# A change to a kernel

A Trainium2 kernel in Tile. Each change is traced through the code before it is run; then its result is given, and at the end why.

## The inputs

From the reference program:

~~~python
D_MODEL = 2048
BATCH = 1
SEQ = 512
DEPTH = 1
A_HEADS = 16
A_KV_HEADS = 4
A_HEAD_DIM = 64
A_GROUP = A_HEADS // A_KV_HEADS
WINDOW = 128
A_BLOCK = 128
A_Q_WIDTH = A_HEADS * A_HEAD_DIM
A_KV_WIDTH = A_KV_HEADS * A_HEAD_DIM
N_BUCKETS = 32
MAX_DISTANCE = 128
B_HEADS = 4
B_KEY_DIM = 128
B_VAL_DIM = 256
B_QK_WIDTH = B_HEADS * B_KEY_DIM
B_V_WIDTH = B_HEADS * B_VAL_DIM
B_GATE_RANK = 16
B_GATE_TAU = 16.0
B_CHUNK = 64
D_FF = -(-(8 * D_MODEL) // (3 * 256)) * 256
EPS = 1e-6
NEG_INF = -1e30
IN_SPLITS = (A_Q_WIDTH, A_KV_WIDTH, A_KV_WIDTH,
             B_QK_WIDTH, B_QK_WIDTH, B_V_WIDTH, B_GATE_RANK, B_V_WIDTH,
             D_MODEL, D_MODEL)
IN_WIDTH = sum(IN_SPLITS)
kernel_name = "hybrid_swa_sink_gla_gated_merge"
_drawn_inputs = setup_inputs
def setup_inputs(seed: int = 0) -> dict:
    key = jax.random.key(seed)
    ks = jax.random.split(key, 20)
    L = DEPTH
    def w(k, shape, fan_in):
        return jax.random.normal(k, shape, jnp.float32) * (fan_in ** -0.5)
    def gain(k, shape):
        return 1.0 + 0.02 * jax.random.normal(k, shape, jnp.float32)
    return {
        "x": jax.random.normal(ks[0], (BATCH, SEQ, D_MODEL), jnp.float32),
        "norm_mix_g": gain(ks[1], (L, D_MODEL)),
        "w_in": w(ks[2], (L, D_MODEL, IN_WIDTH), D_MODEL),
        "sinks": 0.5 * jax.random.normal(ks[3], (L, A_HEADS), jnp.float32),
        "rel_bias": 0.5 * jax.random.normal(ks[4], (N_BUCKETS, A_HEADS), jnp.float32),
        "w_gate_up": w(ks[5], (L, B_GATE_RANK, B_QK_WIDTH), B_GATE_RANK),
        "b_gate": 0.1 * jax.random.normal(ks[6], (L, B_QK_WIDTH), jnp.float32),
        "gla_norm_g": gain(ks[7], (L, B_VAL_DIM)),
        "w_proj_a": w(ks[8], (L, A_Q_WIDTH, D_MODEL), A_Q_WIDTH),
        "w_proj_b": w(ks[9], (L, B_V_WIDTH, D_MODEL), B_V_WIDTH),
        "w_out": w(ks[10], (L, D_MODEL, D_MODEL), D_MODEL),
        "norm_ffn_g": gain(ks[11], (L, D_MODEL)),
        "w_ffn_gate": w(ks[12], (L, D_MODEL, D_FF), D_MODEL),
        "w_ffn_up": w(ks[13], (L, D_MODEL, D_FF), D_MODEL),
        "w_ffn_down": w(ks[14], (L, D_FF, D_MODEL), D_FF),
        "norm_final_g": gain(ks[15], (D_MODEL,)),
    }
def setup_inputs(seed=0):
    import zlib
    import numpy as np
    out = dict(_drawn_inputs(seed))
    spreads = {}
    factors = {'norm_mix_g': 3.677,
     'sinks': 64.0,
     'b_gate': 3.666,
     'gla_norm_g': 8.0,
     'norm_ffn_g': 12.559,
     'norm_final_g': 7.537}
    for name, (base, spread) in spreads.items():
        noise = np.random.default_rng([zlib.crc32(name.encode()), seed]).standard_normal(out[name].shape)
        drawn = base * np.exp(spread * noise) if base else spread * noise
        out[name] = __import__('jax').numpy.asarray(drawn.astype(out[name].dtype))
    for name, factor in factors.items():
        out[name] = (out[name] * factor).astype(out[name].dtype)
    return out
~~~

## The kernel

This version passes the check below. Parts that the changes do not touch are left out, as marked.

~~~python
# ... lines 1 to 5 stand in the diff
from concourse import mybir
from concourse.masks import make_identity
from concourse._compat import with_exitstack
F32 = mybir.dt.float32
F32R = mybir.dt.float32r
U8 = mybir.dt.uint8
AF = mybir.ActivationFunctionType
ALU = mybir.AluOpType
AX = mybir.AxisListType
P = 128
D = 2048
T = 512
KD = D // P
NT = T // P
A_HEADS, A_KV, HD = 16, 4, 64
WINDOW = 128
N_BUCKETS, MAX_DISTANCE = 32, 128
B_HEADS, DK, DV, CHUNK = 4, 128, 256, 64
NCH = T // CHUNK
RANK = 16
TAU = 16.0
FF = 5632
NB = FF // T
EPS = 1e-6
NEG_INF = -1e30
QA0 = 0
KA0 = QA0 + A_HEADS * HD
VA0 = KA0 + A_KV * HD
QB0 = VA0 + A_KV * HD
KB0 = QB0 + B_HEADS * DK
VB0 = KB0 + B_HEADS * DK
GL0 = VB0 + B_HEADS * DV
OG0 = GL0 + RANK
# ... lines 39 to 45 stand in the diff
    outside = np.full((A_HEADS, TLEN), NEG_INF, np.float32)
    for t in range(TLEN):
        dist = 255 - t
        if 0 <= dist < WINDOW:
            if dist < max_exact:
                bucket = dist
            else:
                bucket = max_exact + int(
                    math.log(dist / max_exact)
                    / math.log(MAX_DISTANCE / max_exact)
                    * (N_BUCKETS - max_exact)
                )
                bucket = min(bucket, N_BUCKETS - 1)
            onehot[bucket, t] = 1.0
# ... lines 60 to 94 stand in the diff
    DRAM = bass.MemoryType.DRAM
    const = ctx.enter_context(tc.tile_pool(name="const", bufs=1))
    wpool = ctx.enter_context(tc.tile_pool(name="wpool", bufs=2))
    tpool = ctx.enter_context(tc.tile_pool(name="tpool", bufs=N_SLOTS))
    small = ctx.enter_context(tc.tile_pool(name="small", bufs=4))
    psm = ctx.enter_context(tc.tile_pool(name="psm", bufs=4, space=PSUM))
    psa = ctx.enter_context(tc.tile_pool(name="psa", bufs=4, space=PSUM))
    dram = ctx.enter_context(tc.tile_pool(name="dram", bufs=1, space=DRAM))
    def slot(name, dtype=F32):
        return tpool.tile([P, T], dtype, tag="t", name=name)
    def mm_bank(name):
# ... lines 106 to 154 stand in the diff
        nc.vector.tensor_scalar(
            out=ms, in0=ssq, scalar1=1.0 / n, scalar2=EPS, op0=ALU.mult, op1=ALU.add
        )
# ... lines 158 to 175 stand in the diff
                rhs=ones[:, 0:1],
# ... lines 177 to 244 stand in the diff
    nc.sync.dma_start(rbt, rel_bias)
    outm = slot("outm")
    nc.sync.dma_start(outm[0:A_HEADS, 0:TLEN], outside)
    ps_rb = aux_bank("ps_rb")
    nc.tensor.matmul(
        ps_rb[0:A_HEADS, 0:TLEN], lhsT=rbt, rhs=oh[0:N_BUCKETS, 0:TLEN], start=True, stop=True
    )
    by_dist = slot("by_dist")
    nc.vector.tensor_tensor(
        out=by_dist[0:A_HEADS, 0:TLEN],
# ... lines 255 to 263 left out
    for m in range(2):
        kf = slot(f"kf_{m}")
        nc.vector.tensor_tensor(out=kf, in0=kv_banks[m], in1=rb1, op=ALU.mult)
        for half in range(2):
            g = 2 * m + half
            rows = slice(half * HD, (half + 1) * HD)
# ... lines 270 to 278 left out
    for m in range(2):
        vf = slot(f"vf_{m}")
        nc.vector.tensor_tensor(out=vf, in0=kv_banks[2 + m], in1=rb1, op=ALU.mult)
        bank = aux_bank(f"ps_v_{m}")
# ... lines 283 to 286 left out
        for n in range(NT):
            src = bank[:, n * P : (n + 1) * P].rearrange("p (g d) -> p g d", g=2)
            hi = vst[n][:, 2 * m : 2 * m + 2, 0, :]
            nc.scalar.copy(hi, src)
            nc.vector.tensor_tensor(
                out=vst[n][:, 2 * m : 2 * m + 2, 1, :],
                in0=src,
                in1=hi.bitcast(F32),
# ... lines 295 to 301 stand in the diff
        mx = small.tile([P, 4], F32, tag="mx", name=f"mx_{g}_{n}")
        den = small.tile([P, 4], F32, tag="den", name=f"den_{g}_{n}")
        ss = []
        for hp in range(2):
            ps = aux_bank(f"ps_s_{g}_{n}_{hp}").rearrange("p (h k) -> p h k", h=2)
            for hh in range(2):
                q = qs[2 * hp + hh][:, n * P : (n + 1) * P]
                nc.tensor.matmul(ps[:, hh, 0:nk], lhsT=q, rhs=kh[g][:, keys], start=True, stop=False)
                nc.tensor.matmul(ps[:, hh, 0:nk], lhsT=q, rhs=kl[g][:, keys], start=False, stop=True)
# ... lines 311 to 324 left out
        nc.scalar.activation(es, es, AF.Exp)
        for h in range(4):
            s = ss[h // 2][:, h % 2, 0:nk]
            nc.scalar.activation(
                s, s, AF.Exp, bias=nmx[:, h : h + 1], accum_out=den[:, h : h + 1]
            )
        rden = small.tile([P, 4], F32, tag="rden", name=f"rden_{g}_{n}")
        nc.vector.tensor_tensor(out=den, in0=den, in1=es, op=ALU.add)
        nc.vector.reciprocal(rden, den)
# ... lines 334 to 339 stand in the diff
            for h in range(4):
                nc.tensor.transpose(
                    out=bank[:, h * P : (h + 1) * P],
                    in_=ss[h // 2][:, h % 2, kb * P : (kb + 1) * P],
                    identity=ident,
                )
            ph = slot(f"ph_{g}_{n}_{kb}", F32R)
            pl = slot(f"pl_{g}_{n}_{kb}", F32R)
            split(ph, pl, bank)
            pTs.append((ph, pl))
        po = aux_bank(f"ps_o_{g}_{n}")
        for i, (ph, pl) in enumerate(pTs):
            v = vst[n - len(pTs) + 1 + i][:, g, :, :].rearrange("p s d -> p (s d)")
            nc.tensor.matmul(po, lhsT=v, rhs=ph, start=(i == 0), stop=False)
            nc.tensor.matmul(po, lhsT=v, rhs=pl, start=False, stop=(i == len(pTs) - 1))
        part = slot(f"part_{g}_{n}")
        nc.scalar.copy(part[0:HD], po[HD:P])
        for h in range(4):
            nc.vector.tensor_tensor(
                out=oA[2 * g + h // 2][(h % 2) * HD : (h % 2 + 1) * HD, n * P : (n + 1) * P],
                in0=po[0:HD, h * P : (h + 1) * P],
# ... lines 361 to 366 stand in the diff
            b = slot(f"bias_{g}_{hp}").rearrange("p (h k) -> p h k", h=2)
            h0 = 4 * g + 2 * hp
            src = bass.AP(
                bias_d.tensor,
                bias_d.offset + h0 * P * TLEN + (P - 1),
                [[TLEN - 1, P], [P * TLEN, 2], [1, 2 * P]],
# ... lines 373 to 379 stand in the diff
            nc.vector.tensor_tensor(out=qf, in0=banks[m], in1=rb1, op=ALU.mult)
            for half in range(2):
                rows = slice(half * HD, (half + 1) * HD)
                other = slice((1 - half) * HD, (2 - half) * HD)
                q = slot(f"q_{g}_{m}_{half}", F32R)
                nc.scalar.activation(q[rows], qf[rows], AF.Copy, scale=HD**-0.5)
                nc.vector.scalar_tensor_tensor(
                    out=q[other],
                    in0=qf[rows],
                    scalar=HD**-0.5,
                    in1=q[rows].bitcast(F32),
                    op0=ALU.mult,
                    op1=ALU.subtract,
# ... lines 393 to 469 stand in the diff
        az = slot(f"az_{h}")
        nc.scalar.activation(az, ps_z, AF.Abs, bias=bcol)
        nc.scalar.activation(az, az, AF.Exp, scale=-1.0)
        nc.scalar.activation(az, az, AF.Ln, bias=1.0)
        lg = slot(f"lg_{h}")
        nc.vector.tensor_scalar(
            out=lg, in0=ps_z, scalar1=bcol, scalar2=0.0, op0=ALU.add, op1=ALU.min
        )
        nc.vector.tensor_tensor(out=lg, in0=lg, in1=az, op=ALU.subtract)
        b = slot(f"b_{h}")
# ... lines 480 to 564 stand in the diff
            s2 = slot(f"obsq_{h}_{m}")
            nc.scalar.activation(s2, o, AF.Square)
            if sq is None:
# ... lines 568 to 594 stand in the diff
            hs.append(slot(f"{name}h_{i}", F32R))
# ... lines 596 to 639 stand in the diff
                in0=hT,
                scalar=gcol,
                in1=zh[m].bitcast(F32),
                op0=ALU.mult,
                op1=ALU.subtract,
            )
            if m == 0:
                nc.scalar.activation(hsq, hT, AF.Square)
            else:
# ... lines 649 to 681 stand in the diff
                fh.append(slot(f"fh_{blk}_{pair}_{m}", F32R))
# ... lines 683 to 761 stand in the diff
~~~

## The check

Each version is built for the chip and then run in the instruction-level simulator with its race detector on. The run must end, and the outputs must be finite and agree with the reference within bounds. A version can fail by a data race, a semaphore race, a deadlock, NaN or inf, wrong values, a read of memory that it has not written, or a refusal by the build. The simulator fills memory that was never written with NaN and refuses most reads of bytes that still belong to an earlier tile. Tile gives a tile its slot at its first write; tiles of one tag take their slots in the order in which the code first writes them, while other ready work may be reordered; a deadlock over slots is found when the kernel is built.

## Change 1, to the kernel above

~~~diff
--- before.py
+++ after.py
@@ -1,5 +1,6 @@
 import math
 from contextlib import ExitStack
+from functools import partial
 import numpy as np
 import concourse.bass as bass
 import concourse.tile as tile
@@ -39,7 +40,8 @@
 GA0 = OG0 + B_HEADS * DV
 GB0 = GA0 + D
 TLEN = 383
-N_SLOTS = 70
+N_SLOTS = 69
+CW = 2048
 def shape_constants():
     max_exact = N_BUCKETS // 2
     onehot = np.zeros((N_BUCKETS, TLEN), np.float32)
@@ -60,35 +62,68 @@
             outside[:, t] = 0.0
     s = np.arange(P)[:, None]
     c = np.arange(T)[None, :] % P
-    causal = ((s // CHUNK == c // CHUNK) & (s <= c)).astype(np.float32)
+    seen = ((s // CHUNK == c // CHUNK) & (s <= c)) | (s // CHUNK < c // CHUNK)
     carry = np.ones((P, T), np.float32)
     carry[:, ::CHUNK] = 0.0
-    return {"onehot": onehot, "outside": outside, "causal": causal, "carry": carry}
+    return {"onehot": onehot, "outside": outside, "seen": seen.astype(np.float32), "carry": carry}
+def weight_pieces(w_in, w_proj_a, w_proj_b, w_out, w_ffn_gate, w_ffn_up, w_ffn_down):
+    pieces = []
+    def cut(w, r0, c0, nk, cols):
+        block = w[r0 : r0 + nk * P, c0 : c0 + cols].reshape(nk, P, cols)
+        pieces.append(block.transpose(1, 0, 2).reshape(P, CW))
+    def pair(w, c0):
+        for r0 in range(0, w.shape[0], 8 * P):
+            cut(w, r0, c0, 8, 2 * P)
+    def wide(w, c0):
+        for r0 in range(0, w.shape[0], T):
+            cut(w, r0, c0, 4, T)
+    wide(w_in, KA0)
+    for g in range(A_KV):
+        pair(w_in, QA0 + g * 2 * P)
+    for c in range(2):
+        wide(w_in, VB0 + c * T)
+        pair(w_in, QB0 + c * 2 * P)
+        pair(w_in, KB0 + c * 2 * P)
+        for h in (2 * c, 2 * c + 1):
+            pair(w_in, OG0 + h * DV)
+    for gate, w in ((GA0, w_proj_a), (GB0, w_proj_b)):
+        for m0 in range(0, KD, 2):
+            pair(w_in, gate + m0 * P)
+            pair(w, m0 * P)
+    for m0 in range(0, KD, 2):
+        pair(w_out, m0 * P)
+    def up(blk):
+        for c0 in (blk * T, blk * T + 2 * P):
+            pair(w_ffn_gate, c0)
+            pair(w_ffn_up, c0)
+    up(0)
+    for blk in range(NB):
+        if blk + 1 < NB:
+            up(blk + 1)
+        for _ in range(2 if blk == NB - 1 else 1):
+            for dq in range(4):
+                cut(w_ffn_down, blk * T, dq * T, 4, T)
+    return np.stack(pieces)
 @with_exitstack
 def hybrid_layer(
     ctx: ExitStack,
     tc: tile.TileContext,
-    x: bass.AP,
-    norm_mix_g: bass.AP,
-    w_in: bass.AP,
+    xT: bass.AP,
+    g_mix: bass.AP,
+    pieces: bass.AP,
+    w_low: bass.AP,
     sinks: bass.AP,
     rel_bias: bass.AP,
     w_gate_up: bass.AP,
     b_gate: bass.AP,
     gla_norm_g: bass.AP,
-    w_proj_a: bass.AP,
-    w_proj_b: bass.AP,
-    w_out: bass.AP,
-    norm_ffn_g: bass.AP,
-    w_ffn_gate: bass.AP,
-    w_ffn_up: bass.AP,
-    w_ffn_down: bass.AP,
-    norm_final_g: bass.AP,
+    g_ffn: bass.AP,
+    g_final: bass.AP,
     onehot: bass.AP,
     outside: bass.AP,
-    causal: bass.AP,
+    seen: bass.AP,
     carry: bass.AP,
-    out: bass.AP,
+    outT: bass.AP,
 ):
     nc = tc.nc
     PSUM = bass.MemoryType.PSUM
@@ -106,49 +141,58 @@
         return psm.tile([P, T], F32, tag="mm", name=name)
     def aux_bank(name):
         return psa.tile([P, T], F32, tag="aux", name=name)
+    def const_from(src, name):
+        t = const.tile(list(src.shape), F32, name=name)
+        nc.sync.dma_start(t, src)
+        return t
+    g_mix_sb = const_from(g_mix, "g_mix_sb")
     ident = const.tile([P, P], F32, name="ident")
     make_identity(nc, ident)
     ones = const.tile([P, P], F32, name="ones")
     nc.vector.memset(ones, 1.0)
     halves = const.tile([P, 4], F32, name="halves")
     nc.vector.memset(halves, -0.5)
-    g_mix = const.tile([P, KD], F32, name="g_mix")
-    with nc.allow_non_contiguous_dma(reason="a gain per partition"):
-        nc.sync.dma_start(g_mix, norm_mix_g[0].rearrange("(k p) -> p k", p=P))
+    mA_d = dram.tile([KD, P, T], F32, name="mA_d")
+    bias_d = dram.tile([A_HEADS, P, TLEN], F32, name="bias_d")
     def split(dst_hi, dst_lo, src):
         nc.scalar.copy(dst_hi, src)
         nc.vector.tensor_tensor(out=dst_lo, in0=src, in1=dst_hi.bitcast(F32), op=ALU.subtract)
-    def load_w(src, ko, cols, name):
-        wf = wpool.tile([P, ko, cols], F32, tag="wf", name=f"wf_{name}")
-        nc.sync.dma_start(wf, src.rearrange("(k p) c -> p k c", p=P))
-        wh = wpool.tile([P, ko, cols], F32R, tag="wh", name=f"wh_{name}")
-        wl = wpool.tile([P, ko, cols], F32R, tag="wl", name=f"wl_{name}")
-        split(wh, wl, wf)
-        return wh, wl
+    n_pieces = pieces.shape[0]
+    ahead = []
+    def load_piece(i):
+        wf = wpool.tile([P, CW], F32, tag="wf", name=f"wf_{i}")
+        wh = wpool.tile([P, CW], F32R, tag="wh", name=f"wh_{i}")
+        wl = wpool.tile([P, CW], F32R, tag="wl", name=f"wl_{i}")
+        if i:
+            nc.sync.dma_start(wf, pieces[i])
+            split(wh, wl, wf)
+        ahead.append((wf, wh, wl))
+    taken = [0]
+    side = []
+    def next_piece(cols, steps=1):
+        i = taken[0]
+        taken[0] += 1
+        if i + 1 < n_pieces:
+            load_piece(i + 1)
+        _, wh, wl = ahead[i]
+        for _ in range(steps):
+            if side:
+                side.pop(0)()
+        return (t.rearrange("p (k c) -> p k c", c=cols) for t in (wh, wl))
     def mm3(ps, ah, al, bh, bl, first, last):
         nc.tensor.matmul(ps, lhsT=ah, rhs=bh, start=first, stop=False)
         nc.tensor.matmul(ps, lhsT=ah, rhs=bl, start=False, stop=False)
         nc.tensor.matmul(ps, lhsT=al, rhs=bh, start=False, stop=last)
-    def project(w, col, rows, rh, rl, name, width=2):
-        nk = rows // P
-        per = 2048 // (P * width)
-        banks = [mm_bank(f"ps_{name}_{m}") for m in range(width)]
-        for k0 in range(0, nk, per):
-            wh, wl = load_w(
-                w[k0 * P : (k0 + per) * P, col : col + P * width], per, P * width, f"{name}_{k0}"
-            )
-            for m in range(width):
-                for j in range(per):
+    def project(rh, rl, name):
+        nk = len(rh)
+        banks = [mm_bank(f"ps_{name}_{m}") for m in range(2)]
+        for k0 in range(0, nk, 8):
+            wh, wl = next_piece(2 * P)
+            for m in range(2):
+                cols = slice(m * P, (m + 1) * P)
+                for j in range(8):
                     k = k0 + j
-                    mm3(
-                        banks[m],
-                        wh[:, j, m * P : (m + 1) * P],
-                        wl[:, j, m * P : (m + 1) * P],
-                        rh[k],
-                        rl[k],
-                        k == 0,
-                        k == nk - 1,
-                    )
+                    mm3(banks[m], wh[:, j, cols], wl[:, j, cols], rh[k], rl[k], k == 0, k == nk - 1)
         return banks
     def inv_rms(ssq, n, name, cols=4):
         ms = small.tile([P, cols], F32, tag="ms", name=f"ms_{name}")
@@ -158,18 +202,18 @@
         r = small.tile([P, cols], F32, tag="rstd", name=f"rstd_{name}")
         nc.gpsimd.tensor_tensor(out=r, in0=ms, in1=halves[:, :cols], op=ALU.pow)
         return r
-    def across(r, name):
+    def across(r, name, cols=4):
         bank = aux_bank(f"ps_b_{name}")
-        for tt in range(NT):
+        for tt in range(cols):
             diag = small.tile([P, P], F32, tag="diag", name=f"diag_{name}_{tt}")
             nc.vector.tensor_scalar_mul(diag, ident, r[:, tt : tt + 1])
             nc.tensor.matmul(
                 bank[:, tt * P : (tt + 1) * P], lhsT=ones, rhs=diag, start=True, stop=True
             )
         return bank
-    def token_sums(sq, name):
+    def token_sums(sq, name, cols=4):
         bank = aux_bank(f"ps_s_{name}")
-        for tt in range(NT):
+        for tt in range(cols):
             nc.tensor.matmul(
                 bank[:, tt : tt + 1],
                 lhsT=sq[:, tt * P : (tt + 1) * P],
@@ -177,68 +221,54 @@
                 start=True,
                 stop=True,
             )
-        return bank[:, 0:NT]
-    xT_d = dram.tile([KD, P, T], F32, name="xT_d")
-    mA_d = dram.tile([KD, P, T], F32, name="mA_d")
-    h_d = dram.tile([T, D], F32, name="h_d")
-    bias_d = dram.tile([A_HEADS, P, TLEN], F32, name="bias_d")
-    uh = [None] * KD
-    ul = [None] * KD
-    ssq = const.tile([P, NT, NT], F32, name="ssq")
+        return bank[:, 0:cols]
+    uh, ul = [], []
+    ssq = const.tile([P, T], F32, name="ssq")
     kv_banks = [mm_bank(f"ps_kv_{m}") for m in range(4)]
+    load_piece(0)
     for c in range(4):
-        xa = []
-        for tt in range(NT):
-            xt = slot(f"x_{c}_{tt}")
-            nc.sync.dma_start(xt, x[0, tt * P : (tt + 1) * P, c * T : (c + 1) * T])
-            xa.append(xt)
-        wh, wl = load_w(w_in[0, c * T : (c + 1) * T, KA0 : KA0 + T], 4, T, f"kv_{c}")
+        if c:
+            wh, wl = next_piece(T)
         for j in range(4):
             k = 4 * c + j
-            bank = aux_bank(f"ps_x_{k}")
-            for tt in range(NT):
-                nc.tensor.transpose(
-                    out=bank[:, tt * P : (tt + 1) * P],
-                    in_=xa[tt][:, j * P : (j + 1) * P],
-                    identity=ident,
-                )
-            uh[k] = slot(f"uh_{k}", F32R)
-            ul[k] = slot(f"ul_{k}", F32R)
-            nc.scalar.activation(uh[k], bank, AF.Copy, scale=g_mix[:, k : k + 1])
+            xt = slot(f"x_{k}")
+            nc.sync.dma_start(xt, xT[k])
+            if c == 0:
+                piece = slice(j * T, (j + 1) * T)
+                wf0, wh0, wl0 = (t[:, piece] for t in ahead[0])
+                nc.sync.dma_start(wf0, pieces[0][:, piece])
+                split(wh0, wl0, wf0)
+            uh.append(slot(f"uh_{k}", F32R))
+            ul.append(slot(f"ul_{k}", F32R))
+            gcol = g_mix_sb[:, k : k + 1]
+            nc.scalar.activation(uh[k], xt, AF.Copy, scale=gcol)
             nc.vector.scalar_tensor_tensor(
                 out=ul[k],
-                in0=bank,
-                scalar=g_mix[:, k : k + 1],
+                in0=xt,
+                scalar=gcol,
                 in1=uh[k].bitcast(F32),
                 op0=ALU.mult,
                 op1=ALU.subtract,
             )
-            xT = slot(f"xT_{k}")
-            nc.scalar.copy(xT, bank)
-            nc.sync.dma_start(xT_d[k], xT)
-        for tt in range(NT):
-            sq = slot(f"xsq_{c}_{tt}")
-            nc.scalar.activation(sq, xa[tt], AF.Square, accum_out=ssq[:, tt, c : c + 1])
+            if k == 0:
+                nc.scalar.activation(ssq, xt, AF.Square)
+            else:
+                sq = slot(f"xsq_{k}")
+                nc.scalar.activation(sq, xt, AF.Square)
+                nc.vector.tensor_tensor(out=ssq, in0=ssq, in1=sq, op=ALU.add)
+        if c == 0:
+            wh, wl = next_piece(T)
         for j in range(4):
             k = 4 * c + j
             for m in range(4):
-                mm3(
-                    kv_banks[m],
-                    wh[:, j, m * P : (m + 1) * P],
-                    wl[:, j, m * P : (m + 1) * P],
-                    uh[k],
-                    ul[k],
-                    k == 0,
-                    k == KD - 1,
-                )
-    ssum = small.tile([P, NT], F32, tag="ssum", name="ssum")
-    nc.vector.tensor_reduce(out=ssum, in_=ssq, axis=AX.X, op=ALU.add)
+                cols = slice(m * P, (m + 1) * P)
+                mm3(kv_banks[m], wh[:, j, cols], wl[:, j, cols], uh[k], ul[k], k == 0, k == KD - 1)
     rstd1 = const.tile([P, NT], F32, name="rstd1")
-    nc.vector.tensor_copy(rstd1, inv_rms(ssum, D, "mix"))
+    nc.vector.tensor_copy(rstd1, inv_rms(token_sums(ssq, "mix"), D, "mix"))
     rb1 = const.tile([P, T], F32, name="rb1")
     nc.vector.tensor_copy(rb1, across(rstd1, "mix"))
     sink_b = const.tile([P, A_HEADS], F32, name="sink_b")
-    nc.sync.dma_start(sink_b, sinks[0:1, :].to_broadcast([P, A_HEADS]))
+    nc.sync.dma_start(sink_b, sinks.to_broadcast([P, A_HEADS]))
     oh = slot("oh")
     nc.sync.dma_start(oh[0:N_BUCKETS, 0:TLEN], onehot)
     rbt = small.tile([N_BUCKETS, A_HEADS], F32, tag="rbt", name="rbt", bufs=1)
@@ -295,7 +325,7 @@
                 op=ALU.subtract,
             )
     oA = [slot(f"oA_{j}") for j in range(A_HEADS // 2)]
-    def attention_block(g, n, qs, bias):
+    def attention_weights(g, n, qs, bias, held):
         lo = 0 if n else P
         keys = slice((n - 1) * P if n else 0, (n + 1) * P)
         nk = 2 * P - lo
@@ -334,6 +364,10 @@
         for h in range(4):
             s = ss[h // 2][:, h % 2, 0:nk]
             nc.vector.tensor_scalar_mul(s, s, rden[:, h : h + 1])
+        held[g, n] = ss
+    def attention_values(g, n, held):
+        ss = held.pop((g, n))
+        nk = 2 * P if n else P
         pTs = []
         for kb in range(nk // P):
             bank = aux_bank(f"ps_pT_{g}_{n}_{kb}")
@@ -361,6 +395,7 @@
                 in1=part[0:HD, h * P : (h + 1) * P],
                 op=ALU.add,
             )
+    held = {}
     for g in range(A_KV):
         bias = []
         for hp in range(2):
@@ -373,7 +408,7 @@
             )
             nc.sync.dma_start(b, src)
             bias.append(b)
-        banks = project(w_in[0], QA0 + g * 4 * HD, D, uh, ul, f"qa{g}")
+        banks = project(uh, ul, f"qa{g}")
         qs = []
         for m in range(2):
             qf = slot(f"qf_{g}_{m}")
@@ -393,77 +428,67 @@
                 )
                 qs.append(q)
         for n in range(NT):
-            attention_block(g, n, qs, bias)
-    carry_sb = const.tile([P, T], F32, name="carry_sb")
-    nc.sync.dma_start(carry_sb, carry)
-    causal_sb = const.tile([P, T], U8, name="causal_sb")
-    causal_f = slot("causal_f")
-    nc.sync.dma_start(causal_f, causal)
-    nc.vector.tensor_copy(causal_sb, causal_f)
-    bg = const.tile([P, B_HEADS], F32, name="bg")
-    gla_g = const.tile([P, 2], F32, name="gla_g")
-    with nc.allow_non_contiguous_dma(reason="a value per partition"):
-        nc.sync.dma_start(bg, b_gate[0].rearrange("(h p) -> p h", p=P))
-        nc.sync.dma_start(gla_g, gla_norm_g[0].rearrange("(v p) -> p v", p=P))
+            side.append(partial(attention_weights, g, n, qs, bias, held))
+            if n:
+                side.append(partial(attention_values, g, n - 1, held))
+        side.append(partial(attention_values, g, NT - 1, held))
+    carry_sb = const_from(carry, "carry_sb")
+    seen_sb = const.tile([P, T], U8, name="seen_sb")
+    seen_f = slot("seen_f")
+    nc.sync.dma_start(seen_f, seen)
+    nc.vector.tensor_copy(seen_sb, seen_f)
+    bg = const_from(b_gate, "bg")
+    gla_g = const_from(gla_norm_g, "gla_g")
     wgu = const.tile([2 * RANK, B_HEADS * DK], F32, name="wgu")
-    nc.sync.dma_start(wgu[0:RANK], w_gate_up[0])
-    nc.sync.dma_start(wgu[RANK : 2 * RANK], w_gate_up[0])
+    nc.sync.dma_start(wgu[0:RANK], w_gate_up)
+    nc.sync.dma_start(wgu[RANK : 2 * RANK], w_gate_up)
     wg = small.tile([P, KD, RANK], F32, tag="wg", name="wg", bufs=1)
-    nc.sync.dma_start(wg, w_in[0, :, GL0 : GL0 + RANK].rearrange("(k p) c -> p k c", p=P))
-    wgs = wpool.tile([P, KD, P], F32R, tag="wh", name="wgs")
-    nc.gpsimd.memset(wgs.bitcast(F32), 0.0)
-    nc.scalar.copy(wgs[:, :, 0:RANK], wg)
-    nc.vector.tensor_tensor(
-        out=wgs[:, :, RANK : 2 * RANK],
-        in0=wg,
-        in1=wgs[:, :, 0:RANK].bitcast(F32),
-        op=ALU.subtract,
-    )
-    ps_gl = mm_bank("ps_gl")
-    for k in range(KD):
-        nc.tensor.matmul(ps_gl, lhsT=wgs[:, k, :], rhs=uh[k], start=(k == 0), stop=False)
-        nc.tensor.matmul(ps_gl, lhsT=wgs[:, k, :], rhs=ul[k], start=False, stop=(k == KD - 1))
+    nc.sync.dma_start(wg, w_low)
     glow = const.tile([2 * RANK, T], F32, name="glow")
-    nc.vector.tensor_tensor(out=glow, in0=ps_gl[0 : 2 * RANK], in1=rb1[0 : 2 * RANK], op=ALU.mult)
+    def low_rank():
+        wgs = wpool.tile([P, KD, P], F32R, tag="wh", name="wgs")
+        nc.gpsimd.memset(wgs.bitcast(F32), 0.0)
+        nc.scalar.copy(wgs[:, :, 0:RANK], wg)
+        nc.vector.tensor_tensor(
+            out=wgs[:, :, RANK : 2 * RANK],
+            in0=wg,
+            in1=wgs[:, :, 0:RANK].bitcast(F32),
+            op=ALU.subtract,
+        )
+        ps_gl = mm_bank("ps_gl")
+        for k in range(KD):
+            nc.tensor.matmul(ps_gl, lhsT=wgs[:, k, :], rhs=uh[k], start=(k == 0), stop=False)
+            nc.tensor.matmul(ps_gl, lhsT=wgs[:, k, :], rhs=ul[k], start=False, stop=(k == KD - 1))
+        nc.vector.tensor_tensor(
+            out=glow, in0=ps_gl[0 : 2 * RANK], in1=rb1[0 : 2 * RANK], op=ALU.mult
+        )
     def gla_values(c):
         banks = [mm_bank(f"ps_vb_{c}_{tt}") for tt in range(NT)]
-        for q in range(4):
-            col = VB0 + c * T
-            wh, wl = load_w(w_in[0, q * T : (q + 1) * T, col : col + T], 4, T, f"vb{c}_{q}")
+        for k0 in range(0, KD, 4):
+            wh, wl = next_piece(T)
             for j in range(4):
-                k = 4 * q + j
+                k = k0 + j
                 for tt in range(NT):
-                    mm3(
-                        banks[tt],
-                        uh[k][:, tt * P : (tt + 1) * P],
-                        ul[k][:, tt * P : (tt + 1) * P],
-                        wh[:, j, :],
-                        wl[:, j, :],
-                        k == 0,
-                        k == KD - 1,
-                    )
+                    cols = slice(tt * P, (tt + 1) * P)
+                    mm3(banks[tt], uh[k][:, cols], ul[k][:, cols], wh[:, j, :], wl[:, j, :], k == 0, k == KD - 1)
         vs = []
         for tt in range(NT):
             v = slot(f"vb_{c}_{tt}")
             nc.scalar.activation(v, banks[tt], AF.Copy, scale=rstd1[:, tt : tt + 1])
             vs.append(v)
         return vs
-    oB = []
-    def gla_head(h, qbank, kbank, obanks, vs):
-        q = slot(f"qb_{h}")
-        nc.vector.tensor_tensor(out=q, in0=qbank, in1=rb1, op=ALU.mult)
-        k = slot(f"kb_{h}")
-        nc.vector.tensor_tensor(out=k, in0=kbank, in1=rb1, op=ALU.mult)
-        og = []
-        for m in range(2):
-            o = slot(f"og_{h}_{m}")
-            nc.vector.tensor_tensor(out=o, in0=obanks[m], in1=rb1, op=ALU.mult)
-            e = slot(f"oge_{h}_{m}")
-            nc.scalar.activation(e, o, AF.Exp, scale=-1.0)
-            nc.vector.tensor_scalar_add(e, e, 1.0)
-            nc.vector.reciprocal(e, e)
-            nc.vector.tensor_tensor(out=o, in0=o, in1=e, op=ALU.mult)
-            og.append(o)
+    def scaled(banks, name):
+        got = []
+        for m, bank in enumerate(banks):
+            t = slot(f"{name}_{m}")
+            nc.vector.tensor_tensor(out=t, in0=bank, in1=rb1, op=ALU.mult)
+            got.append(t)
+        return got
+    oB = [None] * (2 * B_HEADS)
+    pairs = [slice(p * P, (p + 1) * P) for p in range(NT)]
+    def chunked(t):
+        return t.rearrange("p (n c) -> p n c", c=CHUNK)
+    def gla_gate(h, q, k, st):
         ps_z = aux_bank(f"ps_z_{h}")
         nc.tensor.matmul(ps_z, lhsT=wgu[:, h * DK : (h + 1) * DK], rhs=glow, start=True, stop=True)
         bcol = bg[:, h : h + 1]
@@ -480,85 +505,112 @@
         nc.vector.tensor_tensor_scan(
             out=b, data0=carry_sb, data1=lg, initial=0.0, op0=ALU.mult, op1=ALU.add
         )
-        bv = b.rearrange("p (n c) -> p n c", c=CHUNK)
-        rest = slot(f"rest_{h}")
+        bv = chunked(b)
+        ks = slot(f"ks_{h}")
         nc.vector.tensor_tensor(
-            out=rest.rearrange("p (n c) -> p n c", c=CHUNK),
+            out=chunked(ks),
             in0=bv[:, :, CHUNK - 1 : CHUNK].to_broadcast([P, NCH, CHUNK]),
             in1=bv,
             op=ALU.subtract,
         )
         decay = small.tile([P, NCH], F32, tag="decay", name=f"decay_{h}")
         nc.scalar.activation(decay, bv[:, :, CHUNK - 1], AF.Exp, scale=1.0 / TAU)
+        dv = decay.rearrange("p (n c) -> p n c", c=2)
+        into = small.tile([P, NT, 2], F32, tag="into", name=f"into_{h}")
+        outof = small.tile([P, NT, 2], F32, tag="outof", name=f"outof_{h}")
+        whole = small.tile([P, NT], F32, tag="whole", name=f"whole_{h}")
+        nc.gpsimd.memset(into, 1.0)
+        nc.gpsimd.memset(outof, 1.0)
+        nc.vector.tensor_copy(into[:, :, 1], dv[:, :, 0])
+        nc.vector.tensor_copy(outof[:, :, 0], dv[:, :, 1])
+        nc.vector.tensor_tensor(out=whole, in0=dv[:, :, 0], in1=dv[:, :, 1], op=ALU.mult)
         eb = slot(f"eb_{h}")
         nc.scalar.activation(eb, b, AF.Exp, scale=1.0 / TAU)
         nc.scalar.activation(b, b, AF.Exp, scale=-1.0 / TAU)
-        nc.scalar.activation(rest, rest, AF.Exp, scale=1.0 / TAU)
+        nc.scalar.activation(ks, ks, AF.Exp, scale=1.0 / TAU)
         nc.vector.scalar_tensor_tensor(
             out=q, in0=q, scalar=DK**-0.5, in1=eb, op0=ALU.mult, op1=ALU.mult
         )
         nc.vector.tensor_tensor(out=b, in0=b, in1=k, op=ALU.mult)
-        nc.vector.tensor_tensor(out=rest, in0=rest, in1=k, op=ALU.mult)
-        ps_k = aux_bank(f"ps_ks_{h}")
-        for tt in range(NT):
-            cols = slice(tt * P, (tt + 1) * P)
-            nc.tensor.transpose(out=ps_k[:, cols], in_=rest[:, cols], identity=ident)
-        ks = slot(f"ks_{h}")
-        nc.scalar.copy(ks, ps_k)
+        nc.vector.tensor_tensor(out=ks, in0=ks, in1=k, op=ALU.mult)
+        q2, ks2 = eb, lg
+        for to, of, by in ((q2, q, into), (ks2, ks, outof)):
+            nc.vector.tensor_tensor(
+                out=chunked(to),
+                in0=chunked(of),
+                in1=by.rearrange("p a (b o) -> p (a b) o", o=1).to_broadcast([P, NCH, CHUNK]),
+                op=ALU.mult,
+            )
+        st.update(q=q, kd=b, ks=ks, q2=q2, ks2=ks2, whole=whole)
+    def gla_scores(h, st):
         ps_t = aux_bank(f"ps_att_{h}")
-        for tt in range(NT):
-            cols = slice(tt * P, (tt + 1) * P)
-            nc.tensor.matmul(ps_t[:, cols], lhsT=b[:, cols], rhs=q[:, cols], start=True, stop=True)
+        for cols in pairs:
+            nc.tensor.matmul(
+                ps_t[:, cols], lhsT=st["kd"][:, cols], rhs=st["q"][:, cols], start=True, stop=True
+            )
+        for p in range(NT):
+            first = slice(p * P, p * P + CHUNK)
+            second = slice(p * P + CHUNK, (p + 1) * P)
+            nc.tensor.matmul(
+                ps_t[0:CHUNK, second],
+                lhsT=st["ks"][:, first],
+                rhs=st["q"][:, second],
+                start=True,
+                stop=True,
+            )
         att = slot(f"att_{h}")
         nc.gpsimd.memset(att, 0.0)
-        nc.vector.copy_predicated(att, causal_sb, ps_t)
-        vcol = (h % 2) * DV
+        nc.vector.copy_predicated(att, seen_sb, ps_t)
+        ps_k = aux_bank(f"ps_ks_{h}")
+        for cols in pairs:
+            nc.tensor.transpose(out=ps_k[:, cols], in_=st["ks2"][:, cols], identity=ident)
+        ksT = slot(f"ksT_{h}")
+        nc.scalar.copy(ksT, ps_k)
+        st.update(att=att, ksT=ksT)
+    def gla_states(h, vs, st):
+        vcol = slice((h % 2) * DV, (h % 2 + 1) * DV)
         states = [None]
-        for n in range(NCH - 1):
-            rows = slice((n % 2) * CHUNK, (n % 2 + 1) * CHUNK)
-            cols = slice((n // 2) * P, (n // 2 + 1) * P)
-            if n % 2 == 0:
-                ps_d = aux_bank(f"ps_d_{h}_{n}")
-                st = slot(f"st_{h}_{n}")
-            half = slice((n % 2) * DV, (n % 2 + 1) * DV)
+        two = [slot(f"st_{h}_{i}") for i in range(2)]
+        for p in range(NT - 1):
+            ps_d = aux_bank(f"ps_d_{h}_{p}")
             nc.tensor.matmul(
-                ps_d[:, half],
-                lhsT=ks[rows, cols],
-                rhs=vs[n // 2][rows, vcol : vcol + DV],
-                start=True,
-                stop=True,
-            )
-            if n == 0:
-                nc.vector.tensor_copy(st[:, half], ps_d[:, half])
+                ps_d[:, 0:DV], lhsT=st["ksT"][:, pairs[p]], rhs=vs[p][:, vcol], start=True, stop=True
+            )
+            s = two[p // 2][:, (p % 2) * DV : (p % 2 + 1) * DV]
+            if p == 0:
+                nc.scalar.copy(s, ps_d[:, 0:DV])
             else:
                 nc.vector.scalar_tensor_tensor(
-                    out=st[:, half],
-                    in0=states[n],
-                    scalar=decay[:, n : n + 1],
-                    in1=ps_d[:, half],
+                    out=s,
+                    in0=states[p],
+                    scalar=st["whole"][:, p : p + 1],
+                    in1=ps_d[:, 0:DV],
                     op0=ALU.mult,
                     op1=ALU.add,
                 )
-            states.append(st[:, half])
-        os_, sq = [], None
+            states.append(s)
+        st["states"] = states
+    def gla_outputs(h, vs, st):
+        sq = None
+        st["o"] = []
         for m in range(2):
             po = aux_bank(f"ps_ob_{h}_{m}")
-            vm = slice(vcol + m * P, vcol + (m + 1) * P)
-            for tt in range(NT):
-                cols = slice(tt * P, (tt + 1) * P)
+            vm = slice((h % 2) * DV + m * P, (h % 2) * DV + (m + 1) * P)
+            for p, cols in enumerate(pairs):
                 nc.tensor.matmul(
-                    po[:, cols], lhsT=vs[tt][:, vm], rhs=att[:, cols], start=True, stop=False
+                    po[:, cols],
+                    lhsT=vs[p][:, vm],
+                    rhs=st["att"][:, cols],
+                    start=True,
+                    stop=(p == 0),
                 )
-                for n in (2 * tt, 2 * tt + 1):
-                    if n == 0:
-                        continue
-                    cc = slice(n * CHUNK, (n + 1) * CHUNK)
+                if p:
                     nc.tensor.matmul(
-                        po[:, cc],
-                        lhsT=states[n][:, m * P : (m + 1) * P],
-                        rhs=q[:, cc],
+                        po[:, cols],
+                        lhsT=st["states"][p][:, m * P : (m + 1) * P],
+                        rhs=st["q2"][:, cols],
                         start=False,
-                        stop=(n % 2 == 1),
+                        stop=True,
                     )
             o = slot(f"ob_{h}_{m}")
             nc.scalar.copy(o, po)
@@ -568,27 +620,39 @@
                 sq = s2
             else:
                 nc.vector.tensor_tensor(out=sq, in0=sq, in1=s2, op=ALU.add)
-            os_.append(o)
-        r = inv_rms(token_sums(sq, f"ob{h}"), DV, f"ob{h}")
-        rb = across(r, f"ob{h}")
+            st["o"].append(o)
+        st["r"] = inv_rms(token_sums(sq, f"ob{h}"), DV, f"ob{h}")
+    def gla_normed(h, st, og):
+        rb = across(st["r"], f"ob{h}")
         for m in range(2):
+            o = st["o"][m]
             nc.vector.scalar_tensor_tensor(
-                out=os_[m],
-                in0=os_[m],
-                scalar=gla_g[:, m : m + 1],
-                in1=rb,
-                op0=ALU.mult,
-                op1=ALU.mult,
-            )
-            nc.vector.tensor_tensor(out=os_[m], in0=os_[m], in1=og[m], op=ALU.mult)
-            oB.append(os_[m])
+                out=o, in0=o, scalar=gla_g[:, m : m + 1], in1=rb, op0=ALU.mult, op1=ALU.mult
+            )
+            nc.vector.tensor_tensor(out=o, in0=o, in1=og[m], op=ALU.mult)
+            oB[2 * h + m] = o
+    def swish(o, name):
+        e = slot(f"e_{name}")
+        nc.scalar.activation(e, o, AF.Exp, scale=-1.0)
+        nc.vector.tensor_scalar_add(e, e, 1.0)
+        nc.vector.reciprocal(e, e)
+        nc.vector.tensor_tensor(out=o, in0=o, in1=e, op=ALU.mult)
+    side.append(low_rank)
     for c in range(2):
         vs = gla_values(c)
-        for h in (2 * c, 2 * c + 1):
-            (qbank,) = project(w_in[0], QB0 + h * DK, D, uh, ul, f"qb{h}", width=1)
-            (kbank,) = project(w_in[0], KB0 + h * DK, D, uh, ul, f"kb{h}", width=1)
-            obanks = project(w_in[0], OG0 + h * DV, D, uh, ul, f"og{h}")
-            gla_head(h, qbank, kbank, obanks, vs)
+        qb = scaled(project(uh, ul, f"qb{c}"), f"qb{c}")
+        kb = scaled(project(uh, ul, f"kb{c}"), f"kb{c}")
+        for i in range(2):
+            h = 2 * c + i
+            st = {}
+            side.append(partial(gla_gate, h, qb[i], kb[i], st))
+            side.append(partial(gla_scores, h, st))
+            side.append(partial(gla_states, h, vs, st))
+            side.append(partial(gla_outputs, h, vs, st))
+            og = scaled(project(uh, ul, f"og{h}"), f"og{h}")
+            for m in range(2):
+                side.append(partial(swish, og[m], f"og{h}_{m}"))
+            side.append(partial(gla_normed, h, st, og))
     def halves_of(tiles, name):
         hs, ls = [], []
         for i, t in enumerate(tiles):
@@ -596,44 +660,45 @@
             ls.append(slot(f"{name}l_{i}", F32R))
             split(hs[i], ls[i], t)
         return hs, ls
-    def gated(col, wp, yh, yl, m0, name):
-        gates = []
-        for m, bank in enumerate(project(w_in[0], col + m0 * P, D, uh, ul, f"g{name}{m0}")):
-            s = slot(f"sg{name}_{m0 + m}")
-            nc.vector.tensor_tensor(out=s, in0=bank, in1=rb1, op=ALU.mult)
+    def gated(yh, yl, m0, name):
+        gates = scaled(project(uh, ul, f"g{name}{m0}"), f"sg{name}{m0}")
+        for s in gates:
             nc.scalar.activation(s, s, AF.Sigmoid)
-            gates.append(s)
-        banks = project(wp, m0 * P, len(yh) * P, yh, yl, f"p{name}{m0}")
+        banks = project(yh, yl, f"p{name}{m0}")
         for s, bank in zip(gates, banks):
             nc.vector.tensor_tensor(out=s, in0=bank, in1=s, op=ALU.mult)
         return gates
+    while any(getattr(f, "func", None) in (attention_weights, attention_values) for f in side):
+        side.pop(0)()
     oAh, oAl = halves_of(oA, "oA")
     for m0 in range(0, KD, 2):
-        for m, y in enumerate(gated(GA0, w_proj_a[0], oAh, oAl, m0, "a")):
+        for m, y in enumerate(gated(oAh, oAl, m0, "a")):
             nc.sync.dma_start(mA_d[m0 + m], y)
+    while side:
+        side.pop(0)()
     oBh, oBl = halves_of(oB, "oB")
     merged = []
     for m0 in range(0, KD, 2):
-        for m, y in enumerate(gated(GB0, w_proj_b[0], oBh, oBl, m0, "b")):
+        for m, y in enumerate(gated(oBh, oBl, m0, "b")):
             ya = slot(f"ya_{m0 + m}")
             nc.sync.dma_start(ya, mA_d[m0 + m])
             nc.vector.tensor_tensor(out=y, in0=y, in1=ya, op=ALU.add)
             merged.append(y)
     mh, ml = halves_of(merged, "mg")
-    g_ffn = const.tile([P, KD], F32, name="g_ffn")
-    with nc.allow_non_contiguous_dma(reason="a gain per partition"):
-        nc.sync.dma_start(g_ffn, norm_ffn_g[0].rearrange("(k p) -> p k", p=P))
+    g_ffn_sb = const_from(g_ffn, "g_ffn_sb")
+    h_d = dram.tile([KD, P, T], F32, name="h_d")
     zh, zl = [], []
     hsq = const.tile([P, T], F32, name="hsq")
     for m0 in range(0, KD, 2):
-        for i, bank in enumerate(project(w_out[0], m0 * P, D, mh, ml, f"wo{m0}")):
+        for i, bank in enumerate(project(mh, ml, f"wo{m0}")):
             m = m0 + i
             hT = slot(f"hT_{m}")
-            nc.sync.dma_start(hT, xT_d[m])
+            nc.sync.dma_start(hT, xT[m])
             nc.vector.tensor_tensor(out=hT, in0=bank, in1=hT, op=ALU.add)
+            nc.sync.dma_start(h_d[m], hT)
             zh.append(slot(f"zh_{m}", F32R))
             zl.append(slot(f"zl_{m}", F32R))
-            gcol = g_ffn[:, m : m + 1]
+            gcol = g_ffn_sb[:, m : m + 1]
             nc.scalar.activation(zh[m], hT, AF.Copy, scale=gcol)
             nc.vector.scalar_tensor_tensor(
                 out=zl[m],
@@ -649,33 +714,25 @@
                 s2 = slot(f"hsq_{m}")
                 nc.scalar.activation(s2, hT, AF.Square)
                 nc.vector.tensor_tensor(out=hsq, in0=hsq, in1=s2, op=ALU.add)
-            bank2 = aux_bank(f"ps_h_{m}")
-            for tt in range(NT):
-                cols = slice(tt * P, (tt + 1) * P)
-                nc.tensor.transpose(out=bank2[:, cols], in_=hT[:, cols], identity=ident)
-            ht = slot(f"ht_{m}")
-            nc.scalar.copy(ht, bank2)
-            nc.sync.dma_start(
-                h_d[:, m * P : (m + 1) * P].rearrange("(t p) d -> p t d", p=P),
-                ht.rearrange("p (t d) -> p t d", t=NT),
-            )
     rb2 = const.tile([P, T], F32, name="rb2")
-    nc.vector.tensor_copy(rb2, across(inv_rms(token_sums(hsq, "ffn"), D, "ffn"), "ffn"))
-    acc = [[None] * 4 for _ in range(NT)]
-    ssq3 = const.tile([P, NT, 4], F32, name="ssq3")
+    def second_norm():
+        nc.vector.tensor_copy(rb2, across(inv_rms(token_sums(hsq, "ffn"), D, "ffn"), "ffn"))
+    acc = [None] * KD
     def ffn_up(blk):
         fh, fl = [], []
         for pair in range(2):
-            col = blk * T + pair * 2 * P
             gs = []
-            for m, bank in enumerate(project(w_ffn_gate[0], col, D, zh, zl, f"fg{blk}_{pair}")):
+            banks = project(zh, zl, f"fg{blk}_{pair}")
+            if blk == 0 and pair == 0:
+                second_norm()
+            for m, bank in enumerate(banks):
                 g = slot(f"g_{blk}_{pair}_{m}")
                 nc.vector.tensor_tensor(out=g, in0=bank, in1=rb2, op=ALU.mult)
                 s = slot(f"gs_{blk}_{pair}_{m}")
                 nc.scalar.activation(s, g, AF.Sigmoid)
                 nc.vector.tensor_tensor(out=g, in0=g, in1=s, op=ALU.mult)
                 gs.append(g)
-            for m, bank in enumerate(project(w_ffn_up[0], col, D, zh, zl, f"fu{blk}_{pair}")):
+            for m, bank in enumerate(project(zh, zl, f"fu{blk}_{pair}")):
                 u = slot(f"u_{blk}_{pair}_{m}")
                 nc.vector.tensor_tensor(out=u, in0=bank, in1=rb2, op=ALU.mult)
                 nc.vector.tensor_tensor(out=u, in0=u, in1=gs[m], op=ALU.mult)
@@ -683,79 +740,93 @@
                 fl.append(slot(f"fl_{blk}_{pair}_{m}", F32R))
                 split(fh[-1], fl[-1], u)
         return fh, fl
-    def ffn_down(blk, fh, fl):
+    def ffn_down(blk, fh, fl, cols, done=None):
         for dq in range(4):
-            wh, wl = load_w(
-                w_ffn_down[0, blk * T : (blk + 1) * T, dq * T : (dq + 1) * T], 4, T, f"fd{blk}_{dq}"
-            )
-            for tt in range(NT):
-                cols = slice(tt * P, (tt + 1) * P)
-                bank = mm_bank(f"ps_fd_{blk}_{dq}_{tt}")
+            wh, wl = next_piece(T)
+            for i in range(4):
+                m = 4 * dq + i
+                bank = mm_bank(f"ps_fd_{blk}_{m}_{cols.start}")
+                ws = slice(i * P, (i + 1) * P)
                 for j in range(4):
-                    mm3(bank, fh[j][:, cols], fl[j][:, cols], wh[:, j, :], wl[:, j, :], j == 0, j == 3)
+                    mm3(bank[:, cols], wh[:, j, ws], wl[:, j, ws], fh[j][:, cols], fl[j][:, cols], j == 0, j == 3)
                 if blk == 0:
-                    a = slot(f"acc_{tt}_{dq}")
-                    nc.sync.dma_start(a, h_d[tt * P : (tt + 1) * P, dq * T : (dq + 1) * T])
-                    acc[tt][dq] = a
-                a = acc[tt][dq]
-                nc.vector.tensor_tensor(out=a, in0=bank, in1=a, op=ALU.add)
-                if blk == NB - 1:
-                    sq = slot(f"osq_{tt}_{dq}")
-                    nc.scalar.activation(sq, a, AF.Square, accum_out=ssq3[:, tt, dq : dq + 1])
+                    acc[m] = slot(f"acc_{m}")
+                    nc.sync.dma_start(acc[m], h_d[m])
+                a = acc[m][:, cols]
+                nc.vector.tensor_tensor(out=a, in0=bank[:, cols], in1=a, op=ALU.add)
+                if done is not None:
+                    done(m, a)
     ff = ffn_up(0)
-    for blk in range(NB):
-        nxt = ffn_up(blk + 1) if blk + 1 < NB else None
-        ffn_down(blk, *ff)
+    for blk in range(NB - 1):
+        nxt = ffn_up(blk + 1)
+        ffn_down(blk, *ff, slice(0, T))
         ff = nxt
-    g_fin = []
-    for dq in range(4):
-        g = slot(f"g_fin_{dq}")
-        nc.sync.dma_start(
-            g, norm_final_g.rearrange("(o d) -> o d", o=1)[:, dq * T : (dq + 1) * T].to_broadcast([P, T])
-        )
-        g_fin.append(g)
-    for tt in range(NT):
-        s3 = small.tile([P, 1], F32, tag="s3", name=f"s3_{tt}")
-        nc.vector.tensor_reduce(out=s3, in_=ssq3[:, tt, :], axis=AX.X, op=ALU.add)
-        r = inv_rms(s3, D, f"fin{tt}", cols=1)
-        for dq in range(4):
-            a = acc[tt][dq]
+    g_final_sb = const_from(g_final, "g_final_sb")
+    HT = T // 2
+    for half in range(2):
+        cols = slice(half * HT, (half + 1) * HT)
+        sums = slot(f"osum_{half}")[:, 0:HT]
+        def squared(m, a):
+            if m == 0:
+                nc.scalar.activation(sums, a, AF.Square)
+            else:
+                s2 = slot(f"osq_{half}_{m}")[:, 0:HT]
+                nc.scalar.activation(s2, a, AF.Square)
+                nc.vector.tensor_tensor(out=sums, in0=sums, in1=s2, op=ALU.add)
+        ffn_down(NB - 1, *ff, cols, done=squared)
+        r = inv_rms(token_sums(sums, f"fin{half}", 2), D, f"fin{half}", 2)
+        rb3 = across(r, f"fin{half}", 2)
+        for m in range(KD):
+            a = acc[m][:, cols]
             nc.vector.scalar_tensor_tensor(
-                out=a, in0=a, scalar=r, in1=g_fin[dq], op0=ALU.mult, op1=ALU.mult
-            )
-            nc.sync.dma_start(out[0, tt * P : (tt + 1) * P, dq * T : (dq + 1) * T], a)
-_INS = [
-    "x",
-    "norm_mix_g",
-    "w_in",
-    "sinks",
-    "rel_bias",
-    "w_gate_up",
-    "b_gate",
-    "gla_norm_g",
-    "w_proj_a",
-    "w_proj_b",
-    "w_out",
-    "norm_ffn_g",
-    "w_ffn_gate",
-    "w_ffn_up",
-    "w_ffn_down",
-    "norm_final_g",
-]
+                out=a,
+                in0=a,
+                scalar=g_final_sb[:, m : m + 1],
+                in1=rb3[:, 0:HT],
+                op0=ALU.mult,
+                op1=ALU.mult,
+            )
+            nc.sync.dma_start(outT[m][:, cols], a)
 def kernel(**inputs):
     import concourse.bacc as bacc
     from concourse.bass_utils import run_bass_kernel_spmd
+    a = {n: np.asarray(v) for n, v in inputs.items()}
+    def by_partition(v):
+        return np.ascontiguousarray(v.reshape(-1, P).T)
     nc = bacc.Bacc("TRN2", target_bir_lowering=False, num_devices=1)
-    given = {n: np.ascontiguousarray(inputs[n]) for n in _INS}
+    w_in = a["w_in"][0]
+    given = {
+        "xT": np.ascontiguousarray(a["x"][0].T).reshape(KD, P, T),
+        "g_mix": by_partition(a["norm_mix_g"][0]),
+        "pieces": weight_pieces(
+            w_in,
+            a["w_proj_a"][0],
+            a["w_proj_b"][0],
+            a["w_out"][0],
+            a["w_ffn_gate"][0],
+            a["w_ffn_up"][0],
+            a["w_ffn_down"][0],
+        ),
+        "w_low": np.ascontiguousarray(
+            w_in[:, GL0 : GL0 + RANK].reshape(KD, P, RANK).transpose(1, 0, 2)
+        ),
+        "sinks": np.ascontiguousarray(a["sinks"][0:1]),
+        "rel_bias": np.ascontiguousarray(a["rel_bias"]),
+        "w_gate_up": np.ascontiguousarray(a["w_gate_up"][0]),
+        "b_gate": by_partition(a["b_gate"][0]),
+        "gla_norm_g": by_partition(a["gla_norm_g"][0]),
+        "g_ffn": by_partition(a["norm_ffn_g"][0]),
+        "g_final": by_partition(a["norm_final_g"]),
+    }
     given.update(shape_constants())
     arrays, args = {}, []
-    for n, a in given.items():
-        arrays[f"in_{n}_dram"] = a
+    for n, v in given.items():
+        arrays[f"in_{n}_dram"] = v
         args.append(
-            nc.dram_tensor(f"in_{n}_dram", a.shape, mybir.dt.from_np(a.dtype), kind="ExternalInput").ap()
+            nc.dram_tensor(f"in_{n}_dram", v.shape, mybir.dt.from_np(v.dtype), kind="ExternalInput").ap()
         )
-    args.append(nc.dram_tensor("out_0_dram", (1, T, D), F32, kind="ExternalOutput").ap())
+    args.append(nc.dram_tensor("out_0_dram", (KD, P, T), F32, kind="ExternalOutput").ap())
     with tile.TileContext(nc) as tc:
         hybrid_layer(tc, *args)
     r = run_bass_kernel_spmd(nc, [arrays], core_ids=[0])
-    return r.results[0]["out_0_dram"]
+    return np.ascontiguousarray(r.results[0]["out_0_dram"].reshape(D, T).T).reshape(1, T, D)
~~~

### Trace

1. The diff in order.
 - Constants: `N_SLOTS = 70` to 69, `CW = 2048`, mask `causal` becomes `seen`.
 - `weight_pieces` packs weights on the host as `[P, 2048]` pieces.
 - `load_piece`/`next_piece` replace `load_w`. `next_piece` also runs one entry of a list `side`.
 - The first phase reads `xT` directly. Piece 0 comes in quarters, and `ssq` is `[P, T]`.
 - Attention splits into `attention_weights` and `attention_values`, both deferred on `side`.
 - `low_rank` and the `gla_*` parts other than `gla_values` are deferred too. GLA works on pairs of chunks.
 - `h_d`, FFN down and the final norm become transposed; the last block runs in two halves.

2. Piece order: does consumption match packing?
 - `wide(w_in, KA0)` gives 4 pieces, taken once per `c`. Each `project(uh, ul, ...)` takes 2, as `pair` cuts 2048 rows into two.
 - Per GLA `c`: 4 wide, 2 q, 2 k, then 2+2 og, on both sides.
 - `gated` takes 2 and then 1 (8 tiles, 1024 rows).
 - FFN: `up(0)`, then `up(blk+1)` and 4 down pieces. The last block's 4 pieces appear twice for its two halves.
 - The orders agree.

3. Piece 0: who writes it before a read? `load_piece(0)` skips its DMA. For j = 0..3 the lines `nc.sync.dma_start(wf0, pieces[0][:, piece])` and `split(wh0, wl0, wf0)` write columns j*512 to (j+1)*512. Only after that does `if c == 0: wh, wl = next_piece(T)` bring in piece 1. All 2048 columns are written before the `mm3` reads, so this closes.

4. GLA pair arithmetic.
 - `ps_t[0:CHUNK, second]` is rewritten with `start=True` after the pair product. Both groups are closed, so cleared bits lose nothing; the Trainium skill's PSUM page says `first_mm` clears bits, not data.
 - Keys of the first chunk decayed to its end, against q of the second chunk, are what `seen` admits through `s // CHUNK < c // CHUNK`.
 - `into`, `outof` and `whole` carry the state over a pair. The values agree.
 - `q2, ks2 = eb, lg` reuse tiles whose old contents were consumed by earlier lines.

5. The `wh` tag has 2 slots. Could `wgs` stick as a third tile? `low_rank` runs inside `next_piece` after `load_piece(i + 1)`, so wh_i and wh_{i+1} hold both slots. The readers of wh_i are later projection matmuls that need only wh_i, wl_i and banks already taken at the start of `project`. `ps_gl` is a third mm bank of 4. Other ready work may be reordered, so no cycle is forced here.

6. Space in bytes.
 - wpool 3 × 2 × 8192 = 49152. tpool 69 × 2048 = 141312. Together 190464.
 - const: seven 2048-byte tiles 14336, three of 512 bytes 1536, small columns about 384. Running total 206720.
 - small: diag 2048, wg 1024, rbt 64, and about eleven tiny tags at 128, near 1408. Total about 211264 of about 212,800.
 - It fits only if `kh`, `kl` and `vst` are not const tiles. Their declarations are left out, but twelve 2 KiB tiles (24576 bytes) would not fit anywhere except tag "t".

7. `side` pop schedule. Each g pushes W0, W1, V0, W2, V1, W3, V2, V3. Each `project` of the q columns makes 2 pops, but entries for g are pushed after g's own project.
 - g=0 project: list empty.
 - g=1: W0, W1 of g0.
 - g=2: V0, W2 of g0.
 - g=3: V1, W3 of g0.
 So 6 of 32 are done when GLA begins. `low_rank` and the GLA parts queue behind the remaining 26.

8. Live slots of tag "t" on reaching g=3.
 - `uh`, `ul`: 32, needed until the gates.
 - `kh`, `kl`: 8 and `vst`: 4, by step 6.
 - Two biases and four `q` per group for g0, g1, g2: 18. g0's remain because its W3 is not yet issued.
 - `held` scores (0,1) and (0,2), two tiles each: 4. A score tile is `[P, 2, 256]` F32, 2 KiB, and step 6 leaves no room for it elsewhere.
 - `oA[0]` and `oA[1]`, first written in V0: 2.
 - Sum 32+12+18+4+2 = 68. `bias_3_0` makes 69, and `bias_3_1` needs a 70th.

9. Could any of the 69 be freed without a later slot? V1 releases score (0,1), but only after its transposes of both key blocks. Between them stand the first writes of `ph_0_1_0` and `pl_0_1_0`, after `bias_3_1` in tag order. The transposes themselves write PSUM banks, and aux has 4, so they might run ahead of the blocked slots. That could free two slots, so the count here is not by itself final. A later place should settle it.

10. Continue in V1 under that most generous reading.
 - With scores (0,1) read early, the count at `bias_3_1` is 68.
 - `ph`, `pl` for two key blocks would take 4 more, 72, before the value matmuls that release them.
 - The last matmuls read both pairs in order. The first pair's matmuls can finish early, leaving 70 when the second `pl` is due.
 - q and bias of g0 still await W3, whose score slots come later in the order. That is over 69 again.

11. An independent count that does not depend on `kh` or bias: the end of the GLA projections, after `og3` is scaled.
 - Pops so far 6 + 24 = 30, so g3's V2 and V3 and all of `low_rank` and GLA are outstanding.
 - `uh`/`ul` 32, `oA` 8, `vb` for both c 8, `qb` and `kb` 8, `og` for four heads 8: 64.
 - Held scores (3,2) and (3,3): 4. `vst[1..3]`: 3. Total 71 against 69.
 - `vb`, `qb`, `kb` and `og` are read only by entries behind V2 and V3. Those two write `ph`, `pl` and `part` slots that follow `og3` in the order. Early transposes could drain scores only as far as PSUM banks.

12. Remaining places, briefly. `rb2` is written in `second_norm()` before its first multiply. `h_d[m]` is written before `acc[m]` loads it. `across(..., 2)` fills the 256 columns that are read. `squared` is called within its own iteration, so `half` and `sums` are the right ones. `while side` drains everything before `halves_of(oB, "oB")`.

13. Weighing. Values, piece order and initialisation hold. The deferral lengthens lifetimes, while the tag loses a slot. Around g=3's biases and V1 the live set exceeds 69, and the freeing readers wait for slots later in the same order; the GLA projections overshoot separately. Such a cycle is found at the build, ahead of any numeric result. The forecast is a slot deadlock, with some doubt because `kh`, `vst` and score declarations are left out.

Verdict before the run: it deadlocks (chance of passing: 14 in 100).

### Result

The version deadlocked.

~~~text
DeadlockException: Deadlock detected!
Tile pl_1_0_0_1668 (needed by I-1670, InstTensorTensor from kernel.py::159) is waiting for a slot of tag 't' of pool 'tpool' (bufs=69); all of that tag's slots are held by bias_1_0_705, bias_1_1_707, bias_2_0_905, bias_2_1_907, bias_3_0_1088, bias_3_1_1090, kh_1_513, kh_2_521, kh_3_527, kl_1_514, kl_2_522, kl_3_528, oA_0_567, oA_1_568, ph_1_0_0_1667, q_1_0_0_891, q_1_0_1_894, q_1_1_0_899, q_1_1_1_902, q_2_0_0_1074, q_2_0_1_1077, q_2_1_0_1082, q_2_1_1_1085, q_3_0_0_1268, q_3_0_1_1271, q_3_1_0_1276, q_3_1_1_1279, s_1_1_0_1570, s_1_1_1_1578, uh_0_101, uh_10_312, uh_11_321, uh_12_384, uh_13_393, u [cut]
Tile ps_pT_1_1_0_1829 (needed by I-1830, InstMatmult from kernel.py::375) is waiting for a slot of tag 'aux' of pool 'psa' (bufs=4); all of that tag's slots are held by ps_o_1_0_1671, ps_pT_1_0_0_1662, ps_s_1_2_0_1736, ps_s_1_2_1_1744.
Tile ps_og0_0_1999 (needed by I-2036, InstMatmult from kernel.py::183) is waiting for a slot of tag 'mm' of pool 'psm' (bufs=4); all of that tag's slots are held by ps_kb0_0_1821, ps_kb0_1_1822, ps_qb0_0_1654, ps_qb0_1_1655.
Tile wh_22_2085 (needed by I-2088, InstTensorCopy from kernel.py::158) is waiting for a slot of tag 'wh' of pool 'wpool' (bufs=2); all of that tag's slots are held by wh_20_1907, wh_21_2002.
Tile wf_24_2262 (needed by I-2265, InstDMACopy from kernel.py::167) is waiting for a slot of tag 'wf' of pool 'wpool' (bufs=2); all of that tag's slots are held by wf_22_2084, wf_23_2173.
If the tiles on a line above must be live at the same time, raise bufs= for their tag or give some of them another tag.
  line 829, in kernel: with tile.TileContext(nc) as tc:
~~~

## Trying a fix

Steps 7 to 9 found it. The message's holders of tag 't' recount to 69 if the cut tail is 32 `uh`/`ul`, 4 `vst` and 4 `vb_0`: 6 bias, 6 `kh`/`kl`, 2 `oA`, 12 `q`, 2 scores and `ph_1_0_0`. `pl_1_0_0` would be the 70th. Each group queues 8 entries and its successor's projection runs 2. A repair must drain a group in the next projection: 4 per piece there, 2 in `gla_values`. `low_rank` would then run at the first piece of `qb0`, where step 5 is too lenient: `wgs` waits for `wh_i`, whose readers first write banks that follow `ps_gl`, which waits for `wgs`. It must run between projections.

~~~diff
--- before.py
+++ after.py
@@ -184,9 +184,9 @@
         nc.tensor.matmul(ps, lhsT=ah, rhs=bl, start=False, stop=False)
         nc.tensor.matmul(ps, lhsT=al, rhs=bh, start=False, stop=last)
-    def project(rh, rl, name):
+    def project(rh, rl, name, steps=1):
         nk = len(rh)
         banks = [mm_bank(f"ps_{name}_{m}") for m in range(2)]
         for k0 in range(0, nk, 8):
-            wh, wl = next_piece(2 * P)
+            wh, wl = next_piece(2 * P, steps)
             for m in range(2):
                 cols = slice(m * P, (m + 1) * P)
@@ -409,5 +409,5 @@
             nc.sync.dma_start(b, src)
             bias.append(b)
-        banks = project(uh, ul, f"qa{g}")
+        banks = project(uh, ul, f"qa{g}", steps=4)
         qs = []
         for m in range(2):
@@ -466,5 +466,5 @@
         banks = [mm_bank(f"ps_vb_{c}_{tt}") for tt in range(NT)]
         for k0 in range(0, KD, 4):
-            wh, wl = next_piece(T)
+            wh, wl = next_piece(T, steps=2)
             for j in range(4):
                 k = k0 + j
@@ -638,5 +638,5 @@
         nc.vector.reciprocal(e, e)
         nc.vector.tensor_tensor(out=o, in0=o, in1=e, op=ALU.mult)
-    side.append(low_rank)
+    low_rank()
     for c in range(2):
         vs = gla_values(c)
~~~

Counted in code order, tag 't' stays near 60 through attention, since group g leaves its bias, `q`, `kh` and `kl` before group g+1 adds its `q`. The GLA projections reach about 61. The tightest place is `gla_outputs` of head 3 inside the gated products: 48 halves and inputs, 20 others, 68 of 69. Left-out temporaries might add one or two in attention, where there is room. The space total is unchanged; values or a later race remain the doubt. Chance of passing: 84 in 100.

The patched version passed the check.

The run confirms that draining one group of attention per later projection, with `low_rank()` called directly, passes the check; the patched version was not run on a chip. The patch cures the fault. It gives up part of the deferral: `low_rank` no longer runs beside a projection's pieces. "It must run between projections" is too strong: by the same argument, a piece after a projection's first would do. "A repair must drain a group in the next projection" is too strong as well: the run shows that this rate is enough, and no rate between change 1's and this one was tried. That hunk was not tested alone, so the cycle claimed for it is unproven. That four `vb_0` and four `vst` fill the list is a guess.

## Why change 1 failed

The rule is the check's: a tile gets its slot at its first write, in code order within a tag, so tiles kept live by postponed readers can fill the tag when those readers first need slots later in that order. Before the change, `attention_block` ran directly in each group's `for n in range(NT)` loop, so one group's readers came before the next group's tiles in the code, and no backlog could form.

On a chip. The build stops while the instructions are being ordered, so no program exists and nothing reaches a chip.

The trace in hindsight. Steps 7 and 8 decided it: the pop schedule and the lifetimes it stretches. The place was wrong.

Step 10, "q and bias of g0 still await W3, whose score slots come later", is false for q: those matmuls write aux banks and need no t-slot. The message shows `ps_s_1_2_0` allocated while `pl_1_0_0` waits. Likely W3 of g0, the last reader of `q_0`, freed slots this way.

Step 13, "Around g=3's biases and V1 the live set exceeds 69", is false as the stop: `bias_3_1` and all four `q_3` hold slots, and the stop is in (1,0). Step 8's "`bias_3_1` needs a 70th" is false in the run for the same reason; step 9 had rightly doubted it.

Step 5, "banks already taken at the start of `project`", is false: a bank's slot is given at its first write, which follows the work that `next_piece` pops at the first piece. No run tested what that does to `ps_gl`.

Step 11's 71 was not run. Steps 6 and 8 rested on left-out declarations; the message confirms `kh`, `kl` and score tiles in tag 't', and the count makes `vst` likely.

To carry over. When work is deferred onto a list drained at a fixed rate, compare entries pushed with entries popped per iteration, and count the tiles the backlog keeps live in the shared tag at each entry that needs a new slot. Credit releases by matmuls that need only a PSUM bank, as long as a bank is free for them and every earlier tile of that bank's tag can get its first write.
